# A change to a kernel

A Trainium2 kernel in raw Bass. Each change is traced through the code before it is run; then its result is given, and at the end why.

## The inputs

From the reference program:

~~~python
D_MODEL = 1024
BATCH = 1
SEQ = 1024
DEPTH = 1
DEC_BATCH = 1
DEC_SEQ = 64
PAST_LEN = 512
CHUNK = 64
D_LRU = 512
N_LRU_HEADS = 8
LRU_HEAD_DIM = D_LRU // N_LRU_HEADS
CONV_WIDTH = 4
LRU_C = 8.0
D_S5 = 512
S5_GROUP = 16
N_S5_GROUPS = D_S5 // S5_GROUP
S5_STATE = 64
D_MIX = D_LRU + D_S5
D_IN = 2 * D_LRU + D_S5
PEER_HEADS = 8
PEER_NKEYS = 128
PEER_EXPERTS = PEER_NKEYS * PEER_NKEYS
PEER_DQ = 256
PEER_TOPK = 16
PEER_BLOCK = 256
EPS = 1e-6
kernel_name = "hybrid_rglru_s5_peer_stream_step"
~~~

The reference program's inputs, by name, type and shape:

~~~text
x_prompt: float32 [1, 1024, 1024]
x_sample: float32 [1, 64, 1024]
cache_conv: float32 [1, 1, 3, 512]
state_lru: float32 [1, 1, 512]
state_s5_re: float32 [1, 1, 32, 64]
state_s5_im: float32 [1, 1, 32, 64]
c_prompt: float32 [1, 1024]
c_sample: float32 [1, 1024]
w_ada: float32 [1, 1024, 6144]
b_ada: float32 [1, 6144]
norm1: float32 [1, 1024]
norm2: float32 [1, 1024]
w_in: float32 [1, 1024, 1536]
conv_w: float32 [1, 4, 512]
conv_b: float32 [1, 512]
lru_wa: float32 [1, 8, 64, 64]
lru_ba: float32 [1, 512]
lru_wx: float32 [1, 8, 64, 64]
lru_bx: float32 [1, 512]
lru_lam: float32 [1, 512]
s5_a_re: float32 [1, 32, 64]
s5_a_im: float32 [1, 32, 64]
s5_log_dt: float32 [1, 32]
s5_b_re: float32 [1, 32, 64, 16]
s5_b_im: float32 [1, 32, 64, 16]
s5_c_re: float32 [1, 32, 16, 64]
s5_c_im: float32 [1, 32, 16, 64]
s5_d: float32 [1, 512]
s5_w_glu: float32 [1, 512, 512]
s5_b_glu: float32 [1, 512]
gn_lru: float32 [1, 512]
gn_s5: float32 [1, 512]
w_out: float32 [1, 1024, 1024]
peer_wq: float32 [1, 1024, 2048]
peer_keys: float32 [1, 8, 2, 128, 128]
peer_u: float32 [1, 16384, 1024]
peer_v: float32 [1, 16384, 1024]
norm_f: float32 [1024]
~~~

## The kernel

This version passes the check below. Parts that the changes do not touch are left out, as marked.

~~~python
from contextlib import ExitStack
import concourse.bass as bass
from concourse import mybir
F32 = mybir.dt.float32
F32R = mybir.dt.float32r
U32 = mybir.dt.uint32
ALU = mybir.AluOpType
ACT = mybir.ActivationFunctionType
AX = mybir.AxisListType
P = 128
DM = 1024
DK = DM // P
SEQ, DSEQ = 1024, 64
NT = SEQ + DSEQ
L = 8
NC, NCS = SEQ // L, DSEQ // L
# ... lines 17 to 24 left out
NTILE = 9
EPS = 1e-6
SLOTS = NC + 1 + NCS + 1
SFLAT = PAIRS * SLOTS
CHUNKS = [(0, 3, 384), (3, 3, 384), (6, 2, 320)]
NS = 4
NSC = NS * P
ND = NT - NSC
NB = ND // 64
DCHUNKS = [(0, 5, 320), (5, 4, 256)]
NROWS = P * P
STEPS = NS * P // 8
TWO_PI = 6.283185307179586
# ... lines 38 to 43 stand in the diff
for _n, _w in (("cT", 16), ("norm1", 8), ("norm2", 8), ("conv_w", 16), ("conv_b", 4), ("ba", 4), ("bx", 4),
               ("lam", 4), ("bglu", 4), ("gnl", 4), ("gns", 4), ("h0", 4), ("cache", 12), ("are", 16), ("aim", 16),
# ... lines 46 to 65 left out
WOUT, X1, MT, JUNK3 = (4416, 39200), 22272, 31488, 32512
# ... lines 67 to 69 left out
CAND, CW2, D1, D0 = 38016, 40320, 42624, 44928
TURN = (23296, 24320, 25344, 4608, 5632, 6656, 7680)
# ... lines 72 to 78 stand in the diff
        def sb(name, shape, dt=F32):
            return ctx.enter_context(nc.sbuf_tensor(name, shape, dt))
# ... lines 81 to 84 left out
        arena = sb("arena", [P, max(ARENA + NPACK, V01 + 4096)])
        def placed(name, off, n):
            return nc.alloc_sbuf_tensor_at(name, [P, n], F32, offset=base + 4 * off)
# ... lines 88 to 95 stand in the diff
        def rounded(name, off, n):
# ... lines 97 to 102 stand in the diff
        ys_buf, w1_buf = placed("ys", YS5, 4352), placed("w_out1", WOUT[1], 4096)
        w1_hi, w1_lo = rounded("w1_hi", W1H, 4096), rounded("w1_lo", WOUT[1], 4096)
        wo_hi, wo_lo = rounded("wo_hi", WOH, 4096), rounded("wo_lo", WOUT[0], 4096)
        prm = placed("prm", PRM, NPACK)
        ident = sb("ident", [P, P])
        ones = sb("ones", [P, 1])
        iota = sb("iota", [P, P])
        mcol = sb("mcol", [P, 48, 2])
        csil = sb("csil", [P, 16])
        a1 = sb("a1", [P, DK, 2])
        a2 = sb("a2", [P, DK, 2])
        s5c = sb("s5c", [P, 24, PAIRS])
        ssq = sb("ssq", [P, 4 * NTILE])
# ... lines 116 to 122 stand in the diff
        k0d = nc.dram_tensor("k0_dram", (GS, 4096), F32, kind="Internal").ap()
        yd = nc.dram_tensor("y_dram", (8, GS, 4, L, W1), F32, kind="Internal").ap()
        g2d = nc.dram_tensor("g2_dram", (P, DM), F32, kind="Internal").ap()
        x1d = nc.dram_tensor("x1_dram", (P, 9216), F32, kind="Internal").ap()
        def ar(off, n, parts=P):
            return arena[0:parts, off:off + n]
        def seg(buf, off, n, parts=P):
            return buf[0:parts, off:off + n]
# ... lines 131 to 152 left out
        def itc(a, b, n, k):
            return ar(ITR + ND * a, ND)[:, bass.ds(64 * b + n, k)]
        dots = s5c[:, 0:2, 0:8]
        acts = s5c[:, 2:4, 0:8]
        uvi = ar(UVI, 1024).bitcast(U32)
        def table_stored(eng, b):
            eng.wait_ge(s(f"table_out{b}"), 16 * ((P - 1 - b) // NTURN + 1))
# ... lines 160 to 166 stand in the diff
        S = {}
        def s(name):
            if name not in S:
                S[name] = sem(name)
            return S[name]
# ... lines 172 to 226 left out
        def modulated(eng, who, stage, dst, sc, sh):
            for q in range(3):
                for j in range(8):
# ... lines 230 to 232 left out
                    width, g = (512, 0) if q < 2 else (DSEQ, 1)
                    at = NT * j + 512 * q
                    out = dst[:, at:at + width] if dst is h2_buf else ar(dst + at, width)
                    if who == "act":
                        nc.scalar.activation(out, b[:, 0:width], ACT.Identity, bias=mcol[:, sh + j, g:g + 1],
                                scale=sc[:, j, g:g + 1]).then_inc(emptied["act"], 1)
# ... lines 239 to 242 left out
        def _(sp):
            def load(dst, src, name, n=16):
                sp.dma_start(dst, src).then_inc(s(name), n)
# ... lines 246 to 269 left out
            with nc.allow_non_contiguous_dma(reason="last rows of a channel-major buffer"):
                stage_emptied(sp, "z", 12)
                for m in range(ML):
                    sp.dma_start(O["conv_p"][:, m, :], ar(XAP + 1027 * m + 1024, 3)).then_inc(s("states_out"), 16)
                    sp.dma_start(O["conv_s"][:, m, :], ar(XAS + 67 * m + 64, 3)).then_inc(s("states_out"), 16)
            def load_mod(n):
                k, c0 = n % 8, 2048 + 2048 * (n // 8)
# ... lines 277 to 301 left out
            sp.dma_start(O["fin"], fin[:, :]).then_inc(s("states_out"), 16)
            stage_emptied(sp, "modT")
            for half in range(2):
                load((w1_buf if half else wo_buf)[:, :].rearrange("p (k n) -> p k n", k=4),
                     A["w_out"][512 * half:512 * half + 512].rearrange("(k p) n -> p k n", p=P), "w_out_in")
# ... lines 307 to 314 stand in the diff
            for t0, t1 in ((4, 7), (7, 8)):
                sp.wait_ge(s("x1_ready"), t1)
                sp.dma_start(x1d[:, 1024 * t0:1024 * t1], ar(X1 + 1024 * t0, 1024 * (t1 - t0))).then_inc(
                    s("x1_out"), 16)
            sp.wait_ge(s("x1_ready"), NTILE)
            sp.dma_start(x1d[0:DSEQ, 8192:9216], ar(X1 + 8192, 1024, DSEQ)).then_inc(s("x1_out"), 16)
            sp.wait_ge(s("x1_out"), 48)
            sp.wait_ge(s("xn2_ready"), NTILE)
# ... lines 323 to 330 left out
            def turn_table(i, first=False, last=False):
                for r in range(2 * TPH):
                    b = r % NTURN
                    sp.wait_ge(s("ut_moved"), 4 * TPH * i + 2 * r + 2)
                    sp.dma_start(u_table[bass.ds(2 * TPH * P * i + P * r, P), :], turn_buf[b][:, :]).then_inc(
# ... lines 336 to 376 left out
            def load_u(t, e):
                sp.wait_ge(s("s_bank_full"), 4 * t + 2 * e - 2)
                load(seg(u_in_buf, 1024 * e, 1024), A["ut"][bass.ds(2 * t + e, 1)].rearrange("t p n -> (t p) n"),
                     f"u_in{e}")
            def load_c(t, u):
                load(seg(c_in_buf, 1152 * u, 1152), coef[bass.ds(t, 1)].rearrange("t p b e n -> (t p) (b e n)"),
                     f"c_in{u}")
            def load_v(t, r):
                load(v_row_buf(r), A["vt"][bass.ds(t, 1)].rearrange("t p n -> (t p) n"), f"v_in{r}")
            def load_step(t, r, first=False):
# ... lines 387 to 396 stand in the diff
            for t in range(2):
# ... lines 398 to 400 left out
            load_u(2, 0)
            sp.wait_ge(s("w_weighed"), 4)
            sp.wait_ge(s("coef_rest"), 16)
            load_c(2, 0)
            load_u(2, 1)
            load_v(2, 2)
            load_step(3, 3, True)
            with sp.Fori(1, 16) as k:
# ... lines 409 to 425 stand in the diff
        def _(pool):
            nc.gpsimd.memset(ident[:, :], 0.0).then_inc(s("ident_zero"), 1)
# ... lines 428 to 478 left out
            def u_rest_of(t, e):
                o = 1024 * e
                pool.wait_ge(s(f"u_hi_ready{e}"), t + 1)
                nc.gpsimd.tensor_tensor(u_lo[:, o:o + 1024], seg(u_in_buf, o, 1024),
                                        u_hi[:, o:o + 1024].bitcast(F32), ALU.subtract).then_inc(
# ... lines 484 to 490 left out
            def gather(n, table, at):
                nc.gpsimd.indirect_dma_start(
                    out=slot(n), out_offset=None, in_=table,
                    in_offset=bass.IndirectOffsetOnAxis(ap=uvi[:, at:at + 1], axis=0)).then_inc(s(f"ring_in{n}"), 16)
            def u_row(g, p):
                if 8 * g + p >= 4:
                    pool.wait_ge(s("u_rows_done"), 8 * g + p - 3)
# ... lines 498 to 500 left out
            def v_row(g, p):
# ... lines 502 to 507 stand in the diff
            for g in range(STEPS + 1):
                for p in range(8):
                    if g < STEPS:
# ... lines 511 to 516 stand in the diff
            full = lambda ins: ins.then_inc(bank_full, 1)
# ... lines 518 to 538 left out
            def turn(stage, nd, src, srcs, ready):
                for q in range(3):
                    pe.wait_ge(s(ready), min(4 * q + 4, NTILE))
# ... lines 542 to 555 left out
            for t in range(NTILE):
                b = bank_for(pe, "us", t)
                c0, n = cols(t)
# ... lines 559 to 608 left out
            for m in range(ML):
                pe.wait_ge(s("xc_ready"), 2 * (m + 1))
                for gate, name in enumerate(("wa", "wx")):
                    for q in range(3):
                        b = bank_for(pe, "gate", 6 * m + 3 * gate + q)
                        width = CHUNKS[q][2]
# ... lines 615 to 620 left out
            for i in range(6):
                both = [(bank_for(pe, "y", 2 * i + e), y_groups(2 * i + e)) for e in range(2)]
                for b, groups in both:
                    for n, g in enumerate(groups):
                        mm(b[:, W1 * n:W1 * n + W1], tt[:, g, :], ut[:, g, :], start=n == 0, stop=False,
                           skip_group_check=True)
                ends = []
                for n in range(len(both[0][1])):
                    for r in range(2):
                        ends = []
                        for b, groups in both:
                            lo, pair = 64 * (groups[n] % 2), groups[n] // 2
                            ends.append(mm(b[:, W1 * n:W1 * n + W1], oc[r][lo:lo + 64, pair, GS:GS + P],
                                           st[r][lo:lo + 64, pair, 0:W1], start=False, stop=r == 1,
                                           skip_group_check=True))
# ... lines 636 to 662 left out
            def token_sums(half):
                for t in range(NTILE):
                    c0, n = cols(t)
# ... lines 666 to 689 left out
            for t in range(NTILE):
                c0, n = cols(t)
# ... lines 692 to 725 left out
            def query(hd, hb, i, c, q, of=0, tiles=(), first=False):
# ... lines 727 to 729 left out
                k0, nk, width = CHUNKS[q]
# ... lines 731 to 739 left out
            def key_scores(hd, c, first=False):
# ... lines 741 to 745 left out
                for t in range(NTILE):
                    c0, n = cols(t)
# ... lines 748 to 814 left out
            ph = [v[:, :].rearrange("p (k n) -> p k n", k=8) for v in (h_hi, h_lo)]
            def scores(t, j, first=False, b0=0):
                e, q = j // 2, j % 2
                c0, nb, width = DCHUNKS[q]
                w = [v[:, 1024 * e:1024 * e + 1024].rearrange("p (k n) -> p k n", k=8) for v in (u_hi, u_lo)]
# ... lines 820 to 840 stand in the diff
                g = 2 * k + (r // 2 - 1)
                for j in range(4):
                    scores(4 * k + r, j)
                    if u == 0 and j == 0:
# ... lines 845 to 850 stand in the diff
            for j in range(4):
                scores(0, j, True)
            for j in range(4):
                scores(1, j, True, b0=4)
# ... lines 855 to 858 left out
                    turn_step(k, r)
# ... lines 860 to 876 stand in the diff
            done = lambda ins: ins.then_inc(emptied["act"], 1)
            act.wait_ge(s("params_in"), 32)
            av(csil[:, :], par("cT"), ACT.Sigmoid).then_inc(s("csig_ready"), 1)
            av(s5c[:, 0, :], par("ldt"), ACT.Exp).then_inc(s("s5_dt_ready"), 1)
            act.wait_ge(s("s5_lrdt_ready"), 1)
            av(s5c[:, 3, :], s5c[:, 1, :], ACT.Exp).then_inc(s("s5_mag_ready"), 1)
            av(s5c[:, 4, :], s5c[:, 1, :], ACT.Exp, scale=float(L)).then_inc(s("s5_mag_ready"), 1)
            act.wait_ge(s("lam_steps"), 1)
            av(lrc[:, 4:8], lrc[:, 0:4], ACT.Exp, scale=-1.0).then_inc(s("lam_from_act"), 1)
            act.wait_ge(s("lam_steps"), 2)
            av(lrc[:, 12:16], lrc[:, 8:12], ACT.Ln).then_inc(s("lam_from_act"), 1)
            for f in range(2):
                act.wait_ge(s("phase_ready"), f + 1)
                av(s5c[:, 8 + 4 * f, :], s5c[:, 7 + 4 * f, :], ACT.Sin).then_inc(s("sin_ready"), 1)
                av(s5c[:, 9 + 4 * f, :], s5c[:, 7 + 4 * f, :], ACT.Sin, scale=0.5).then_inc(s("sin_ready"), 1)
# ... lines 892 to 894 left out
            act.wait_ge(s("x_in"), 32)
            for t in range(NTILE):
# ... lines 897 to 899 left out
                av(ar(JUNK0, 1024, n), ar(X0 + 1024 * t, 1024, n), ACT.Square, accum_out=ssq[0:n, t:t + 1]).then_inc(
                    s("ssq1"), 1)
            act.wait_ge(s("mean_squares_ready"), 2)
            av(ssq[:, 18:26], ssq[:, 9:17], ACT.Sqrt).then_inc(s("roots_ready"), 1)
            av(ssq[0:DSEQ, 26:27], ssq[0:DSEQ, 17:18], ACT.Sqrt).then_inc(s("roots_ready"), 1)
# ... lines 905 to 948 left out
            for m in range(ML):
                for gate, (dst, bias) in enumerate(((RG, "ba"), (IG, "bx"))):
                    for q in range(3):
                        b = filled(act, "gate", 6 * m + 3 * gate + q)
                        width = CHUNKS[q][2]
# ... lines 954 to 1035 left out
            def head_moves(h, first, last=False):
# ... lines 1037 to 1039 left out
                def q_move(c, q):
                    act.wait_ge(s("q_full"), 3 * (2 * h + c) + q + 1)
                    width = CHUNKS[q][2]
# ... lines 1043 to 1084 left out
            for a in range(3):
                for q in range(2):
                    act.wait_ge(s("picksT_full"), 2 * a + q + 1)
                    width = (512, DSEQ)[q]
# ... lines 1089 to 1092 left out
            def u_first(t, e, raw=None, first=False):
# ... lines 1094 to 1097 left out
                nc.scalar.copy(u_hi[:, 1024 * e:1024 * e + 1024],
                               seg(u_in_buf, 1024 * e, 1024) if raw is None else ar(raw, 1024)).then_inc(
                    s(f"u_hi_ready{e}"), 1)
            def first_rows(b, g):
# ... lines 1102 to 1107 left out
                av(rows, rows, ACT.Relu, scale=-1.0, bias=ones[:, :]).then_inc(s("i1_rows_ready"), 1)
            def move_block(b, buf, fresh=False, first=False, last=False):
# ... lines 1110 to 1115 left out
                for g in range(8):
                    act.wait_ge(s("c_full"), 8 * b + g + 1)
                    for half in range(2):
                        n0 = 8 * g + 4 * half
                        nc.scalar.copy(out[:, :, n0:n0 + 4],
                                       ps[2 * (g % 4) + half][:, :].rearrange("p (i n) -> p i n", n=4)).then_inc(
# ... lines 1122 to 1127 left out
            move_block(1, 1, fresh=True)
            with act.Fori(1, NB // 2) as i:
# ... lines 1130 to 1135 stand in the diff
                for j in range(4):
                    c0, nb, width = DCHUNKS[j % 2]
                    o = 1152 * r + ND * (j // 2) + 64 * c0
                    act.wait_ge(s("s_bank_full"), 4 * t + j + 1)
# ... lines 1140 to 1150 stand in the diff
                act.dma_start(*last_coefs(t0, t1)).then_inc(s(name), 16)
            act.wait_ge(s("c_moved"), 16 * NB)
            store_last(0, 2, "coef_first")
            act.wait_ge(s("s_bank_full"), 2)
            u_first(1, 0, U1P)
            act.wait_ge(s("coef_out1"), 16 * (NB // 2))
            for r in range(4):
                act_step(r, r, first=r == 0, early=True, b0=4 * (r == 1))
            with act.Fori(1, 15) as k:
                for r in range(4):
# ... lines 1161 to 1188 stand in the diff
        @block.vector
        def _(dve):
            V = nc.vector
            chain = [0]
            def link(ins):
                chain[0] += 1
                ins.then_inc(s("dve_chain"), 1)
                dve.wait_ge(s("dve_chain"), chain[0])
            def tt(o, a, b, op):
                return V.tensor_tensor(o, a, b, op)
            def ts(o, a, x, y, op0, op1=None):
                return V.tensor_scalar(o, a, x, y, op0, op1) if op1 is not None else V.tensor_scalar(o, a, x, None, op0)
            done = lambda ins: ins.then_inc(emptied["dve"], 1)
            C = lambda i: s5c[:, i, :]
# ... lines 1203 to 1210 left out
            ts(lrc[:, 8:12], lrc[:, 4:8], 1.0, None, ALU.add).then_inc(s("lam_steps"), 1)
# ... lines 1212 to 1224 left out
            for f in range(2):
                ph, t = C(7 + 4 * f), C(5)
# ... lines 1227 to 1451 left out
            for m in range(ML + 1):
                if m == 1:
                    dve.wait_ge(s("g2_out"), 16)
                    V.tensor_copy(w1_hi[:, :], w1_buf[:, :]).then_inc(s("wo_split"), 1)
                if m == 2:
                    dve.wait_ge(s("wo_split"), 3)
                    tt(w1_lo[:, :], w1_buf[:, :], w1_hi[:, :].bitcast(F32), ALU.subtract).then_inc(s("wo_split"), 1)
# ... lines 1459 to 1477 left out
            def normed(t):
                n = cols(t)[1]
                ts(ar(xn2_at(t), 1024, n), ar(X1 + 1024 * t, 1024, n), rms3[0:n, 20 + t:21 + t], None,
                   ALU.mult).then_inc(s("xn2_ready"), 1)
            def split_tile(t):
                c0, n = cols(t)
                part = lambda v: v[:, :].rearrange("p (k n) -> p k n", k=4)[:, :, c0:c0 + n]
                link(V.tensor_copy(part(ys_hi), part(ys_buf)))
# ... lines 1486 to 1492 stand in the diff
                    split_tile(t + 2)
                n, g = cols(t)[1], t // 8
                for nh in range(2):
                    m0, m1 = ar(MT + 512 * nh, 512, n), ar(X1 + 1024 * t + 512 * nh, 512, n)
# ... lines 1497 to 1509 left out
                if t == 5:
                    dve.wait_ge(s("ssq3"), 4)
                    ts(rms3[:, 10:14], rms3[:, 0:4], 1.0 / DM, EPS, ALU.mult, ALU.add).then_inc(
                        s("mean_squares_ready"), 1)
                if t == 6:
                    dve.wait_ge(s("roots_ready"), 5)
# ... lines 1516 to 1519 left out
            dve.wait_ge(s("ssq3"), NTILE)
            ts(rms3[:, 14:18], rms3[:, 4:8], 1.0 / DM, EPS, ALU.mult, ALU.add).then_inc(s("mean_squares_ready"), 1)
            ts(rms3[0:DSEQ, 18:19], rms3[0:DSEQ, 8:9], 1.0 / DM, EPS, ALU.mult, ALU.add).then_inc(
                s("mean_squares_ready"), 1)
            dve.wait_ge(s("roots_ready"), 7)
# ... lines 1525 to 1654 left out
            tt(h_lo[:, :].rearrange("p (k n) -> p k n", k=8),
               seg(h2_buf, 0, 8704).rearrange("p (k n) -> p k n", k=8)[:, :, NSC:NT],
               h_hi[:, :].rearrange("p (k n) -> p k n", k=8).bitcast(F32), ALU.subtract).then_inc(s("h_split"), 1)
# ... lines 1658 to 1678 left out
            dve.wait_ge(s("h_rows_ready"), 2 * NS)
            def dot(g, u, p):
                dve.wait_ge(s(f"ring_in{2 * (p % 4)}"), 32 * g + 16 * (p // 4) + 16)
                row = slot(2 * (p % 4))
                V.scalar_tensor_tensor(out=row, in0=row, scalar=1.0, in1=h_rows[:, bass.ds(1024 * tile_of[0], 1024)],
                                       op0=ALU.mult, op1=ALU.mult, accum_out=dots[:, u, p:p + 1]).then_inc(
                    s("u_rows_done"), 1)
            def weights_of(g, u):
                dve.wait_ge(s("acts_ready"), g + 1)
                tt(acts[:, u, :], acts[:, u, :], gates[:, bass.ds(8 * g, 8)], ALU.mult).then_inc(s("pick_weights"), 1)
# ... lines 1689 to 1706 stand in the diff
                dve.wait_ge(s(f"u_hi_ready{e}"), t + 1)
                tt(u_lo[:, o:o + 1024], seg(u_in_buf, o, 1024) if raw is None else ar(raw, 1024),
                   u_hi[:, o:o + 1024].bitcast(F32),
                   ALU.subtract).then_inc(s(f"u_lo_ready{e}"), 1)
            def weigh(k, r, j):
                t, u, e, (c0, nb, width) = 4 * k + r, r % 2, j // 2, DCHUNKS[j % 2]
                if j == 0:
                    dve.wait_ge(s(f"c_in{u}"), 32 * k + 16 * (r // 2) + 16)
                dve.wait_ge(s("s_gelu"), 4 * t + j + 1)
# ... lines 1716 to 1733 stand in the diff
                        u_rest(t + 1, 0)
            tile_of = [0, 0]
            for p in range(8):
                dot(0, 0, p)
                if p == 4:
                    u_rest(1, 0, U1P)
# ... lines 1740 to 1749 stand in the diff
                add_row(0, 0, p, True)
                if p > 3:
# ... lines 1752 to 1757 stand in the diff
            with dve.Fori(1, 4) as k:
                for r in range(4):
                    dve_step(k, r)
# ... lines 1761 to 1767 stand in the diff
            for r in range(4):
                dve_step(15, r, last=r == 3)
# ... lines 1770 to 1814 stand in the diff
                s("mean_squares_ready"), 1)
# ... lines 1816 to 1823 stand in the diff
_OUTS = {"yp": (P, L, DM), "ys": (DSEQ, DM), "conv_p": (P, ML, 3), "conv_s": (P, ML, 3), "fin": (P, 72)}
def kernel(**inputs):
# ... lines 1826 to 1867 left out
    A, O, arrays = {}, {}, {}
    for name, shape in _ROWS.items():
        arrays[f"in_{name}"] = np.ascontiguousarray(data[name])
        assert arrays[f"in_{name}"].shape == shape, (name, arrays[f"in_{name}"].shape)
        A[name] = nc.dram_tensor(f"in_{name}", shape, F32, kind="ExternalInput").ap()
    for name, shape in _OUTS.items():
        O[name] = nc.dram_tensor(f"out_{name}", shape, F32, kind="ExternalOutput").ap()
    trunk(nc, A, O)
    r = run(nc, [arrays], core_ids=[0]).results[0]
    yp = r["out_yp"].reshape(1, SEQ, DM)
    ys = r["out_ys"].reshape(L, NCS, DM).transpose(1, 0, 2).reshape(1, DSEQ, DM)
# ... lines 1879 to 1885 left out
~~~

## The check

Each version is built for the chip and then run in the instruction-level simulator with its race detector on. The run must end, and the outputs must be finite and agree with the reference within bounds. A version can fail by a data race, a semaphore race, a deadlock, NaN or inf, wrong values, a read of memory that it has not written, or a refusal by the build. The simulator fills memory that was never written with NaN and refuses most reads of bytes that still belong to an earlier tile.

## Change 1, to the kernel above

~~~diff
--- before.py
+++ after.py
@@ -38,6 +38,8 @@
 MAGIC = 12582912.0
 NEG = -3.0e38
 NLINK = 20
+BACK = {4: 0, 5: 2, 6: 4, 7: 6, 8: 0}
+LAST = (0, 1, 2, 4, 5, 3, 6, 7, 8)
 NCAND = 4 * 16 + 12 * 4
 PACK = {}
 _at = 0
@@ -72,7 +74,8 @@
 NTURN, TPH = 7, 14
 HHI, HLO, RING, UR, UH, YSP, GATE, UVI, HROW = 0, 4608, 9216, 17408, 19456, 21504, 25600, 26112, 27136
 PQ, CB, ITR = 9216, 31232, 23552
-V23, YB, WR, CBD, V01, U1P = 31232, 35328, 39936, 44544, 47616, 21504
+V23, YB, VH3, WH, WR, CBD, V01, U1P = 31232, 35328, 37888, 38912, 41216, 45824, 48128, 21504
+VH012, YF = 22528, (41216, 45824)
 XL, NF, JUNK4, G2L = 0, 17408, 18432, 19456
 def trunk(nc, A, O):
     with ExitStack() as ctx:
@@ -88,8 +91,10 @@
         h2_buf, wq_buf = placed("h2", H2T, 8704), placed("wq", WQ, 4096)
         turn_buf = [placed(f"u_turn{b}", at, 1024) for b, at in enumerate(TURN)]
         u_in_buf, c_in_buf = placed("u_raw", UR, 2048), placed("c_raw", CBD, 2304)
-        w_in_buf, y_sum_buf = placed("w", WR, 4608), placed("y_sum", YB, 4608)
-        ring_buf, h_rows, y_rows = placed("ring", RING, 8192), placed("h_rows", HROW, 4096), placed("y_rows", YSP, 4096)
+        w_in_buf, y_sum_buf = placed("w", WR, 4608), placed("y_sum", YB, 2560)
+        ring_buf, h_rows = placed("ring", RING, 8192), placed("h_rows", HROW, 4096)
+        y_rows = placed("y_rows", YSP, 1024)
+        v_bufs = [placed("v_rows01", V01, 4096), placed("v_rows23", V23, 4096)]
         gates = placed("gates", GATE, 512)
         x1_buf, norm_f_buf = placed("x1", XL, 9216), placed("norm_f", NF, 1024)
         square_buf, g2_buf = placed("square", JUNK4, 1024), placed("g2_row", G2L, 1024)
@@ -97,6 +102,10 @@
             return nc.alloc_sbuf_tensor_at(name, [P, n], F32R, offset=base + 4 * off)
         h_hi, h_lo = rounded("h_hi", HHI, 4608), rounded("h_lo", HLO, 4608)
         u_hi, u_lo = rounded("u_hi", UH, 2048), rounded("u_lo", UR, 2048)
+        v_hi = [rounded(f"v_hi{r}", VH012 + 1024 * r if r < 3 else VH3, 1024) for r in range(4)]
+        v_lo = [rounded(f"v_lo{r}", (V01 if r < 2 else V23) + 2048 * (r % 2), 1024) for r in range(4)]
+        w_hi = [rounded(f"w_hi{r}", WH + ND * ((r + 2) % 4), ND) for r in range(4)]
+        w_lo = [rounded(f"w_lo{r}", WR + 1152 * r, ND) for r in range(4)]
         yl_hi, yl_lo = rounded("yl_hi", YLH, 4352), rounded("yl_lo", YL, 4352)
         yl_buf, wo_buf = placed("yl", YL, 4352), placed("w_out0", WOUT[0], 4096)
         ys_hi, ys_lo = rounded("ys_hi", SQ[1], 4352), rounded("ys_lo", YS5, 4352)
@@ -116,7 +125,7 @@
         lrc = sb("lrc", [P, 24])
         fin = sb("fin", [P, 72])
         rms3 = sb("rms3", [P, 30])
-        rms4 = sb("rms4", [P, 30])
+        rms4 = rms3
         ps = [ctx.enter_context(nc.psum_tensor(f"ps{i}", [P, 512], F32)) for i in range(8)]
         coef = nc.dram_tensor("coef_dram", (64, P, NB, 2, 64), F32, kind="Internal").ap()
         u_table = nc.dram_tensor("u_table", (NROWS, DM), F32, kind="Internal").ap()
@@ -160,7 +169,11 @@
         def slot(n):
             return seg(ring_buf, 1024 * n, 1024)
         def v_row_buf(r):
-            return ar((V01 if r < 2 else V23) + 2048 * (r % 2), 2048)
+            return seg(v_bufs[r // 2], 2048 * (r % 2), 2048)
+        def y_tile(t):
+            return y_rows[:, :] if t == 0 else seg(h_rows, 1024 * (t - 1), 1024)
+        def y_full(d):
+            return ar(YF[d // 4] + ND * (d % 4), ND)
         def last_coefs(t0, t1):
             return (coef[t0:t1, :, NB - 1, :, :].rearrange("g p e n -> p g (e n)"),
                     ar(CB + P * t0, P * (t1 - t0)).rearrange("p (g n) -> p g n", n=P))
@@ -307,8 +320,8 @@
             stage_emptied(sp, "g1")
             sp.dma_start(g2d, ar(G2B, 1024)).then_inc(s("g2_out"), 16)
             sp.wait_ge(s("ys5_ready"), ML)
-            load(ar(X1, 8192).rearrange("p (k d) -> p k d", k=8), A["xp"], "x_again_in")
-            load(ar(X1 + 8192, 1024, DSEQ), A["xs"], "x_again_in")
+            load(ar(X1, 8192).rearrange("p (k d) -> p k d", k=8), A["xp"], "x_in")
+            load(ar(X1 + 8192, 1024, DSEQ), A["xs"], "x_in")
             sp.wait_ge(s("g2_out"), 16)
             sp.wait_ge(s("x1_ready"), 4)
             sp.dma_start(x1d[:, 0:4096], ar(X1, 4096)).then_inc(s("x1_first_out"), 16)
@@ -387,10 +400,13 @@
                 load_u(t, 0)
                 sp.wait_ge(s("w_weighed"), 4 * t - 4)
                 load_c(t, r % 2)
-                load_u(t, 1)
+                if r % 2 == 0:
+                    load_u(t, 1)
                 if not first:
                     sp.wait_ge(s("v_bank_full"), 8 * t - 8 * (r % 2) - 16)
                 load_v(t, r)
+                if r % 2:
+                    load_u(t, 1)
             sp.wait_ge(s("coef_out0"), 16 * (NB // 2))
             sp.wait_ge(s("coef_out1"), 16 * (NB // 2))
             sp.wait_ge(s("coef_first"), 16)
@@ -409,17 +425,18 @@
                 for r in range(4):
                     load_step(4 * k + r, r)
             sp.wait_ge(s("s_bank_full"), 4 * 64 - 2)
-            load(seg(g2_buf, 0, 1024), g2d, "g2_back")
-            load(seg(norm_f_buf, 0, 1024), A["norm_f"], "norm_f_in")
+            load(seg(g2_buf, 0, 1024), g2d, "g2_out")
+            load(seg(norm_f_buf, 0, 1024), A["norm_f"], "params_in")
             sp.wait_ge(s("s_bank_full"), 4 * 64)
             load(seg(x1_buf, 0, 3072), x1d[:, 0:3072], "x1_back")
             load(seg(x1_buf, 3072, 5120), x1d[:, 3072:8192], "v_in0")
             load(seg(x1_buf, 8192, 1024, DSEQ), x1d[0:DSEQ, 8192:9216], "v_in0")
-            for t in range(8):
-                sp.wait_ge(s("y_ready"), t + 1)
-                sp.dma_start(O["yp"][:, t, :], seg(x1_buf, 1024 * t, 1024)).then_inc(s("y_out"), 16)
-            sp.wait_ge(s("y_ready"), 9)
-            sp.dma_start(O["ys"], seg(x1_buf, 8192, 1024, DSEQ)).then_inc(s("y_out"), 16)
+            for i, t in enumerate(LAST):
+                sp.wait_ge(s("y_ready"), i + 1)
+                if t < 8:
+                    sp.dma_start(O["yp"][:, t, :], seg(x1_buf, 1024 * t, 1024)).then_inc(s("y_out"), 16)
+                else:
+                    sp.dma_start(O["ys"], seg(x1_buf, 8192, 1024, DSEQ)).then_inc(s("y_out"), 16)
             sp.wait_ge(s("y_out"), 16 * 9)
             sp.wait_ge(s("states_out"), 16 * 9)
         @block.gpsimd
@@ -502,6 +519,11 @@
                 if 8 * g + p >= 4:
                     pool.wait_ge(s("v_rows_done"), 8 * g + p - 3)
                 gather(2 * (p % 4) + 1, v_table, 16 * g + 8 + p)
+            def v_rest(t):
+                r = t % 4
+                pool.wait_ge(s("v_hi_ready"), t + 1)
+                nc.gpsimd.tensor_tensor(v_lo[r][:, :], v_row_buf(r)[:, 0:1024], v_hi[r][:, :].bitcast(F32),
+                                        ALU.subtract).then_inc(s("v_lo_ready"), 1)
             pool.wait_ge(s("indices_ready"), 1)
             for b in range(NTURN):
                 table_stored(pool, b)
@@ -511,6 +533,18 @@
                         u_row(g, p)
                     if g > 0:
                         v_row(g - 1, p)
+                    if g % 2 and p == 6:
+                        v_rest(g - 1)
+                    if g and g % 2 == 0 and p == 0:
+                        v_rest(g - 1)
+            pool.wait_ge(s("g2_out"), 32)
+            pool.wait_ge(s("x1_back"), 16)
+            for t in range(NS - 1):
+                pool.wait_ge(s("v_rows_done"), P * (t + 1))
+                x = seg(x1_buf, 1024 * t, 1024)
+                nc.gpsimd.tensor_tensor(y_tile(t), y_tile(t), g2_buf[:, :], ALU.mult).then_inc(s("x2_first"), 1)
+                pool.wait_ge(s("x2_first"), 2 * t + 1)
+                nc.gpsimd.tensor_tensor(x, y_tile(t), x, ALU.add).then_inc(s("x2_first"), 1)
         @block.tensor
         def _(pe):
             mm = nc.tensor.matmul
@@ -820,21 +854,28 @@
                 if q == 0:
                     pe.wait_ge(s(f"u_lo_ready{e}"), t + 1)
                 if not first:
-                    pe.wait_ge(s("s_gelu"), 4 * t + j - 3)
+                    pe.wait_ge(s("s_gelu"), 4 * t + j - 1)
                 for k in range(8):
                     for n, (a, b) in enumerate(parts):
-                        last = mm(ps[b0 + j][:, 0:width], w[a][:, k, :], ph[b][:, k, 64 * c0:64 * c0 + width],
+                        last = mm(ps[b0 + j if first else j % 2][:, 0:width], w[a][:, k, :], ph[b][:, k, 64 * c0:64 * c0 + width],
                                   start=k == 0 and n == 0, stop=k == 7 and n == 2)
                 last.then_inc(s("s_bank_full"), 1)
             def values(g, wp, m, first=False):
-                d, (c0, nb, width) = m // 2, DCHUNKS[m % 2]
-                if not (first and m < 4):
-                    pe.wait_ge(s("y_added"), 16 * g + m - 3)
-                for n in range(4):
-                    r, e = 2 * wp + n // 2, n % 2
-                    ow = 2304 * wp + 1152 * (n // 2) + ND * e + 64 * c0
-                    last = mm(ps[4 + m % 4][:, 0:width], v_row_buf(r)[:, 1024 * e + P * d:1024 * e + P * d + P],
-                              seg(w_in_buf, ow, width), start=n == 0, stop=n == 3)
+                d, q, (c0, nb, width) = m // 2, m % 2, DCHUNKS[m % 2]
+                if q == 0:
+                    out, begin = ps[2 + d % 2][:, 0:width], True
+                    if not (first and d < 2):
+                        pe.wait_ge(s("y_added"), 8 * g + d - 1)
+                else:
+                    out, begin = ps[4 + d // 2][:, width * (d % 2):width * (d % 2) + width], first and d % 2 == 0
+                for r in (2 * wp, 2 * wp + 1):
+                    for i, (v, w) in enumerate(((v_hi, w_hi), (v_lo, w_hi), (v_hi, w_lo))):
+                        mm(out, v[r][:, P * d:P * d + P], w[r][:, 64 * c0:64 * c0 + width],
+                           start=begin and r % 2 == 0 and i == 0, stop=False, skip_group_check=True)
+                for r in (2 * wp, 2 * wp + 1):
+                    last = mm(out, v_row_buf(r)[:, 1024 + P * d:1024 + P * d + P],
+                              seg(w_in_buf, 1152 * r + ND + 64 * c0, width), start=False, stop=r % 2 == 1,
+                              skip_group_check=True)
                 last.then_inc(s("v_bank_full"), 1)
             def turn_step(k, r, first=False):
                 wp, u = 1 - r // 2, r % 2
@@ -845,6 +886,8 @@
                         for n in range(2):
                             pe.wait_ge(s(f"v_in{2 * wp + n}"), 16 * k + 16 * (r // 2))
                         pe.wait_ge(s("w_weighed"), 16 * k + 8 * (r // 2))
+                        pe.wait_ge(s("v_lo_ready"), 4 * k + 2 * (r // 2))
+                        pe.wait_ge(s("w_lo_ready"), 8 * k + 4 * (r // 2))
                     for m in (8 * u + 2 * j, 8 * u + 2 * j + 1):
                         values(g, wp, m, first)
             pe.wait_ge(s("h_split"), 2)
@@ -860,17 +903,30 @@
             for n in range(2, 4):
                 pe.wait_ge(s(f"v_in{n}"), 16 * 16)
             pe.wait_ge(s("w_weighed"), 4 * 64)
-            for m in range(16):
-                values(31, 1, m)
-            pe.wait_ge(s("y_scaled"), 8)
-            for t in range(NS, NTILE):
+            pe.wait_ge(s("v_lo_ready"), 64)
+            pe.wait_ge(s("w_lo_ready"), 2 * 64)
+            def turn_back(t):
                 c0, n = cols(t)
-                if t >= NS + 4:
-                    pe.wait_ge(s("x2_done"), t - 3)
                 for d in range(8):
-                    last = nc.tensor.transpose(ps[2 * (t % 4) + d // 4][0:n, P * (d % 4):P * (d % 4) + P],
-                                               seg(y_sum_buf, ND * d + c0 - NSC, n), ident[:, :])
+                    last = nc.tensor.transpose(ps[BACK[t] + d // 4][0:n, P * (d % 4):P * (d % 4) + P],
+                                               y_full(d)[:, c0 - NSC:c0 - NSC + n], ident[:, :])
                 last.then_inc(s("yT_full"), 1)
+            for d in range(8):
+                values(31, 1, 2 * d)
+            for d in range(8):
+                values(31, 1, 2 * d + 1)
+                if d == 3:
+                    pe.wait_ge(s("s_gelu"), 4 * 64)
+                    pe.wait_ge(s("y_scaled"), 8)
+                    turn_back(4)
+                if d == 5:
+                    pe.wait_ge(s("y_added"), 8 * 32)
+                    turn_back(5)
+            pe.wait_ge(s("y_scaled"), 16)
+            turn_back(6)
+            turn_back(7)
+            pe.wait_ge(s("x2_done"), 1)
+            turn_back(8)
         @block.scalar
         def _(act):
             av = nc.scalar.activation
@@ -1130,6 +1186,14 @@
                 move_block(2 * i, 0)
                 move_block(2 * i + 1, 1)
             move_block(NB - 1, 0, last=True)
+            def v_first(t, r, half):
+                act.wait_ge(s(f"v_in{r}"), 4 * (t - r) + 16)
+                nc.scalar.copy(v_hi[r][:, :], v_row_buf(r)[:, 0:1024]).then_inc(s("v_hi_ready"), 1)
+            def w_first(t, r, q):
+                c0, nb, width = DCHUNKS[q]
+                act.wait_ge(s("w_weighed"), 4 * t + q + 1)
+                nc.scalar.copy(w_hi[r][:, 64 * c0:64 * c0 + width],
+                               seg(w_in_buf, 1152 * r + 64 * c0, width)).then_inc(s("w_hi_ready"), 1)
             def act_step(t, r, first=False, early=False, last=False, b0=0):
                 if r % 2 == 0 and not early:
                     act.wait_ge(s("v_bank_full"), 8 * t - 16)
@@ -1140,11 +1204,24 @@
                     av(seg(w_in_buf, o, width), ps[b0 + j][:, 0:width], ACT.Gelu_apprx_tanh).then_inc(s("s_gelu"), 1)
                     if j == 0 and not (early and r < 2):
                         u_first(t, 1)
+                    if j == 0 and r % 2 and not (early and r < 2):
+                        v_first(t - 1, r - 1, r // 2)
+                    if j == 1 and r % 2 and not (early and r < 2):
+                        v_first(t, r, r // 2)
                     if j == 3 and first:
                         act.wait_ge(s("s_bank_full"), 4)
                         u_first(1, 1, U1P + 1024)
+                    if j in (1, 2) and not (early and r < 2):
+                        w_first(t, r, j - 1)
                     if j == 2 and not (first or last):
                         u_first(t + 1, 0)
+                if early and r == 1:
+                    act.wait_ge(s("u_lo_ready1"), 2)
+                    v_first(0, 0, 0)
+                    v_first(1, 1, 0)
+                if early and r < 2:
+                    for q in range(2):
+                        w_first(t, r, q)
                 act.wait_ge(s("u_rows_done"), 8 * t + 8)
                 av(acts[:, r % 2, :], dots[:, r % 2, :], ACT.Gelu_apprx_tanh).then_inc(s("acts_ready"), 1)
             def store_last(t0, t1, name):
@@ -1161,28 +1238,39 @@
                     act_step(4 * k + r, r)
             for r in range(4):
                 act_step(60 + r, r, last=r == 3)
-            def square_of(t):
+            def square_of(i):
+                t = LAST[i]
                 n = cols(t)[1]
-                act.wait_ge(s("x2_done"), t + 1)
-                if t:
-                    act.wait_ge(s("ssq4"), t)
+                if i < 3:
+                    act.wait_ge(s("x2_first"), 2 * i + 2)
+                else:
+                    act.wait_ge(s("x2_done"), i - 2)
+                if i:
+                    act.wait_ge(s("ssq4"), i)
                 else:
                     act.wait_ge(s("ssq3"), NTILE)
                 av(seg(square_buf, 0, 1024, n), seg(x1_buf, 1024 * t, 1024, n), ACT.Square,
-                   accum_out=rms4[0:n, t:t + 1]).then_inc(s("ssq4"), 1)
+                   accum_out=rms4[0:n, i:i + 1]).then_inc(s("ssq4"), 1)
+            act.wait_ge(s("v_bank_full"), 16 * 31)
+            act.wait_ge(s("w_weighed"), 4 * 64)
             for d in range(8):
-                act.wait_ge(s("y_added"), 16 * 31 + 2 * d + 2)
-                for g, (c0, n) in enumerate(((0, SEQ - NSC), (SEQ - NSC, DSEQ))):
-                    y = seg(y_sum_buf, ND * d + c0, n)
-                    last = av(y, y, ACT.Identity, scale=mcol[:, 40 + d, g:g + 1])
+                act.wait_ge(s("y_added"), 8 * 31 + d + 1)
+                av(y_full(d)[:, 0:320], seg(y_sum_buf, 320 * d, 320), ACT.Identity,
+                   scale=mcol[:, 40 + d, 0:1]).then_inc(s("y_scaled"), 1)
+            for d in range(8):
+                act.wait_ge(s("v_bank_full"), 16 * 31 + 8 + d + 1)
+                b = ps[4 + d // 2][:, 256 * (d % 2):256 * (d % 2) + 256]
+                for g, c0, c1 in ((0, 0, 192), (1, 192, 256)):
+                    last = av(y_full(d)[:, 320 + c0:320 + c1], b[:, c0:c1], ACT.Identity,
+                              scale=mcol[:, 40 + d, g:g + 1])
                 last.then_inc(s("y_scaled"), 1)
-                if 1 <= d < NS:
-                    square_of(d - 1)
-                if d == 5:
+                if d in (0, 1, 2):
+                    square_of(d)
+                if d == 4:
                     act.wait_ge(s("mean_squares_ready"), 8)
                     av(rms4[:, 20:23], rms4[:, 10:13], ACT.Sqrt).then_inc(s("roots_ready"), 1)
-            for t in range(NS - 1, NTILE):
-                square_of(t)
+            for i in range(3, NTILE):
+                square_of(i)
             act.wait_ge(s("mean_squares_ready"), 10)
             av(rms4[:, 23:28], rms4[:, 13:18], ACT.Sqrt).then_inc(s("roots_ready"), 1)
             av(rms4[0:DSEQ, 28:29], rms4[0:DSEQ, 18:19], ACT.Sqrt).then_inc(s("roots_ready"), 1)
@@ -1486,7 +1574,7 @@
                 tt(part(ys_lo), part(ys_buf), part(ys_hi).bitcast(F32), ALU.subtract).then_inc(s("yl_split"), 1)
             split_tile(0)
             split_tile(1)
-            dve.wait_ge(s("x_again_in"), 32)
+            dve.wait_ge(s("x_in"), 64)
             stage_emptied(dve, "g1")
             for t in range(NTILE):
                 if t + 2 < NTILE:
@@ -1689,18 +1777,20 @@
                 dve.wait_ge(s("pick_weights"), g + 1)
             def add_row(g, u, p, first=False):
                 dve.wait_ge(s(f"ring_in{2 * (p % 4) + 1}"), 32 * g + 16 * (p // 4) + 16)
-                if not (first and p == 0):
-                    dve.wait_ge(s("v_rows_done"), 8 * g + p)
-                y = y_rows[:, bass.ds(1024 * tile_of[1], 1024)]
+                y = y_tile(tile_of[1])
+                if first and p == 0:
+                    dve.wait_ge(s("u_rows_done"), P * tile_of[1] + 8)
+                    ts(y, slot(2 * (p % 4) + 1), acts[:, u, p:p + 1], None, ALU.mult).then_inc(s("v_rows_done"), 1)
+                    return
+                dve.wait_ge(s("v_rows_done"), 8 * g + p)
                 V.scalar_tensor_tensor(out=y, in0=slot(2 * (p % 4) + 1), scalar=acts[:, u, p:p + 1], in1=y,
                                        op0=ALU.mult, op1=ALU.add).then_inc(s("v_rows_done"), 1)
-            def add_up(t, m, first=False):
-                c0, nb, width = DCHUNKS[m % 2]
-                dve.wait_ge(s("v_bank_full"), 16 * t + m + 1)
+            def add_up(t, d, first=False, last=False):
+                dve.wait_ge(s("v_bank_full"), 16 * t + (d if last else 2 * d) + 1)
                 if not first:
-                    dve.wait_ge(s("y_added"), 16 * t + m - 15)
-                y = seg(y_sum_buf, ND * (m // 2) + 64 * c0, width)
-                v = ps[4 + m % 4][:, 0:width]
+                    dve.wait_ge(s("y_added"), 8 * t + d - 7)
+                y = seg(y_sum_buf, 320 * d, 320)
+                v = ps[2 + d % 2][:, 0:320]
                 (V.tensor_copy(y, v) if first else tt(y, v, y, ALU.add)).then_inc(s("y_added"), 1)
             def u_rest(t, e, raw=None):
                 o = 1024 * e
@@ -1716,18 +1806,26 @@
                 w = seg(w_in_buf, 1152 * r + ND * e + 64 * c0, width).rearrange("p (b n) -> p b n", n=64)
                 c = seg(c_in_buf, 1152 * u, 1152).rearrange("p (b e n) -> p b e n", b=NB, e=2)[:, c0:c0 + nb, e, :]
                 tt(w, w, c, ALU.mult).then_inc(s("w_weighed"), 1)
-            def dve_step(k, r, early=False, last=False):
+            def w_rest(k, r, q):
+                c0, nb, width = DCHUNKS[q]
+                dve.wait_ge(s("w_hi_ready"), 8 * k + 2 * r + q + 1)
+                tt(w_lo[r][:, 64 * c0:64 * c0 + width], seg(w_in_buf, 1152 * r + 64 * c0, width),
+                   w_hi[r][:, 64 * c0:64 * c0 + width].bitcast(F32), ALU.subtract).then_inc(s("w_lo_ready"), 1)
+            def dve_step(k, r, early=False, last=False, new_tile=False):
                 t, u = 4 * k + r, r % 2
                 g = 2 * k + (r // 2 - 1)
                 for j in range(4):
                     weigh(k, r, j)
                     if j == 0:
                         weights_of(t - 1, 1 - u)
+                    if j > 1:
+                        w_rest(k, r, j - 2)
                     for n in range(2):
                         p = 2 * j + n
                         dot(t, u, p)
-                        add_up(g, 8 * u + p, early)
-                        add_row(t - 1, 1 - u, p)
+                        if n == 0:
+                            add_up(g, 4 * u + j, early)
+                        add_row(t - 1, 1 - u, p, new_tile)
                     if j == 0:
                         u_rest(t, 1)
                     if j == 2 and not last:
@@ -1740,10 +1838,9 @@
             for j in range(4):
                 weigh(0, 0, j)
             u_rest(1, 1, U1P + 1024)
-            for e in range(2):
-                dve.wait_ge(s(f"u_lo_ready{e}"), 2)
-            V.memset(y_rows[:, :], 0.0).then_inc(s("y_clear"), 1)
-            dve.wait_ge(s("y_clear"), 1)
+            dve.wait_ge(s("u_lo_ready0"), 2)
+            for q in range(2):
+                w_rest(0, 0, q)
             weights_of(0, 0)
             for p in range(8):
                 dot(1, 1, p)
@@ -1752,6 +1849,8 @@
                     weigh(0, 1, p - 4)
                 if p == 6:
                     u_rest(2, 0)
+            for q in range(2):
+                w_rest(0, 1, q)
             dve.wait_ge(s("coef_rest"), 16)
             for r in range(2, 4):
                 dve_step(0, r, early=True)
@@ -1761,7 +1860,7 @@
             for s4 in range(1, NS):
                 for r in range(4):
                     tile_of = [s4, s4 if r else s4 - 1]
-                    dve_step(4 * s4, r)
+                    dve_step(4 * s4, r, new_tile=r == 1)
                 with dve.Fori(4 * s4 + 1, 4 * s4 + (4 if s4 < NS - 1 else 3)) as k:
                     for r in range(4):
                         dve_step(k, r)
@@ -1770,45 +1869,42 @@
             weights_of(63, 1)
             def sparse_sum(t):
                 dve.wait_ge(s("v_rows_done"), P * (t + 1))
-                y = seg(y_rows, 1024 * t, 1024)
+                y = y_tile(t)
                 link(tt(y, y, g2_buf[:, :], ALU.mult))
                 x = seg(x1_buf, 1024 * t, 1024)
                 tt(x, y, x, ALU.add).then_inc(s("x2_done"), 1)
-            def scaled_out(t):
+            def scaled_out(i):
+                t = LAST[i]
                 n = cols(t)[1]
                 x = seg(x1_buf, 1024 * t, 1024, n)
-                V.scalar_tensor_tensor(out=x, in0=x, scalar=rms4[0:n, 20 + t:21 + t], in1=seg(norm_f_buf, 0, 1024, n),
+                V.scalar_tensor_tensor(out=x, in0=x, scalar=rms4[0:n, 20 + i:21 + i], in1=seg(norm_f_buf, 0, 1024, n),
                                        op0=ALU.mult, op1=ALU.mult).then_inc(s("y_ready"), 1)
-            for m in range(16):
-                add_up(31, m)
-                if m == 3:
-                    dve.wait_ge(s("g2_back"), 16)
-                    dve.wait_ge(s("x1_back"), 16)
-                if m in (3, 5, 7):
-                    sparse_sum((m - 3) // 2)
-                if m >= 8:
-                    add_row(63, 1, m - 8)
-                if m == 10:
-                    dve.wait_ge(s("ssq4"), NS - 1)
-                    ts(rms4[:, 10:13], rms4[:, 0:3], 1.0 / DM, EPS, ALU.mult, ALU.add).then_inc(
-                        s("mean_squares_ready"), 1)
-                if m == 13:
-                    dve.wait_ge(s("roots_ready"), 8)
-                    link(V.reciprocal(rms4[:, 20:23], rms4[:, 20:23]))
-                    dve.wait_ge(s("norm_f_in"), 16)
-                if m >= 13:
-                    scaled_out(m - 13)
-            dve.wait_ge(s("v_in0"), 16 * 16 + 32)
-            sparse_sum(NS - 1)
-            for t in range(NS, NTILE):
+            def dense_sum(t):
                 n = cols(t)[1]
-                dve.wait_ge(s("yT_full"), t - NS + 1)
+                dve.wait_ge(s("yT_full"), (4, 5, 6, 7, 8).index(t) + 1)
                 for half in range(2):
                     x = seg(x1_buf, 1024 * t + 512 * half, 512, n)
-                    last = tt(x, ps[2 * (t % 4) + half][0:n, :], x, ALU.add)
+                    last = tt(x, ps[BACK[t] + half][0:n, :], x, ALU.add)
                     if half == 0:
                         link(last)
                 last.then_inc(s("x2_done"), 1)
+            for d in range(8):
+                add_up(31, d, last=True)
+                add_row(63, 1, d)
+            dve.wait_ge(s("ssq4"), 3)
+            ts(rms4[:, 10:13], rms4[:, 0:3], 1.0 / DM, EPS, ALU.mult, ALU.add).then_inc(s("mean_squares_ready"), 1)
+            dve.wait_ge(s("v_in0"), 16 * 16 + 32)
+            dense_sum(4)
+            dve.wait_ge(s("roots_ready"), 8)
+            link(V.reciprocal(rms4[:, 20:23], rms4[:, 20:23]))
+            dve.wait_ge(s("params_in"), 48)
+            for i in range(3):
+                scaled_out(i)
+            dense_sum(5)
+            dve.wait_ge(s("g2_out"), 32)
+            sparse_sum(NS - 1)
+            for t in (6, 7, 8):
+                dense_sum(t)
             dve.wait_ge(s("ssq4"), NTILE)
             ts(rms4[:, 13:18], rms4[:, 3:8], 1.0 / DM, EPS, ALU.mult, ALU.add).then_inc(s("mean_squares_ready"), 1)
             ts(rms4[0:DSEQ, 18:19], rms4[0:DSEQ, 8:9], 1.0 / DM, EPS, ALU.mult, ALU.add).then_inc(
@@ -1816,8 +1912,8 @@
             dve.wait_ge(s("roots_ready"), 10)
             link(V.reciprocal(rms4[:, 23:28], rms4[:, 23:28]))
             link(V.reciprocal(rms4[0:DSEQ, 28:29], rms4[0:DSEQ, 28:29]))
-            for t in range(NS - 1, NTILE):
-                scaled_out(t)
+            for i in range(3, NTILE):
+                scaled_out(i)
 _ROWS = {"pack": (P, NPACK), "b_ada": (2, 6 * DM), "ddiag": (GS, DL), "w_ada": (DM, 6 * DM), "xp": (P, L, DM),
          "xs": (DSEQ, DM), "w_in": (DM, DIN), "w_glu": (DL, DL), "w_out": (DM, DM), "keys": (P, 2048),
          "wq": (HEADS, P, 2048), "ut": (P, P, DM), "vt": (64, P, 2048), "norm_f": (P, DM)}
~~~

### Trace

1. The diff in order.
- Constants: BACK, LAST. The map gains VH3=37888, WH=38912, WR=41216, CBD=45824, V01=48128, VH012=22528 and YF.
- Buffers: y_sum shrinks to 2560 words and y_rows to 1024. New names are v_hi, v_lo, w_hi, w_lo and v_bufs. `rms4 = rms3`.
- Helpers y_tile and y_full are added; v_row_buf goes through v_bufs.
- load_step orders the second u half after v for odd r. Stores follow LAST.
- Pool: v_rest, and three sparse sums that raise x2_first.
- PE: scores move to `ps[b0 + j if first else j % 2]` with wait `4 * t + j - 1`. values uses banks 2,3 (q=0) and 4 to 7 (q=1). The tail is rewritten with turn_back.
- ACT: v_first and w_first; y scaling reads y_sum and banks 4 to 7; square_of follows LAST.
- DVE: add_row starts each tile, add_up covers 320 columns of `ps[2 + d % 2]`, w_rest and dense_sum are new, the memset is gone.

2. Space. The arena is at least 52224 words, or 208896 B. The printed small tensors are 128+1+128+96+16+16+16+384+36+24+72+30 = 947 words (PAIRS taken as 16), 3788 B. The sum is 212684 B against about 212,800 B (224 KiB less the 16 KiB scratch and small reserves). It fits by about 100 B; lines 81 to 84 and any padding are unseen.

3. Overlaps in the step phase, in words. y_rows is 21504..22528, v_hi0..2 is 22528..25600, then gates at 25600, h_rows 27136..31232, v_rows23 31232..35328, y_sum 35328..37888, v_hi3 to 38912, w_hi to 41216, w to 45824, c_raw to 48128, v_rows01 to 52224. These are disjoint. U1P covers 21504..23552, so it overlaps y_rows and v_hi0. ACT waits `u_lo_ready1` >= 2 before `v_first(0, 0, 0)`, and DVE waits `u_lo_ready0` >= 2 before add_row. Both readers of each half are then done.

4. Do w_hi, v_hi3 or y_sum overwrite CB (two buffers, 31232..39424 and 39424..47616) before it is stored? w_hi0 is at 40064 and w_hi1 at 40640, both in the second buffer; ACT waits `coef_out1` >= 16 * (NB // 2) before its first step, so that buffer is stored by then. w_hi2 and w_hi3 need w_weighed of t=2 and 3, which DVE gives only after `coef_rest` >= 16. y_sum is first written after that same wait. v_hi3 follows the load of v_in3, which SP issues after its own coef_rest wait. Closed.

5. Reused semaphores. x_in is waited at 32 and then 64, with the second pair of loads much later. g2_out reaches 16 before the store's readers and 32 from the reload. v_in0 gets 16 loads (256), then 32 more, and its wait is 288. The new loads come after s_bank_full 256; PE's `scores(63, 3)` needs s_gelu 254, hence ACT past step 61, and `v_first(60, 0, 0)` with its wait of 256 lies in step 61. Whether params_in has other users is in left-out lines.

6. Value banks in the first trip. `scores(0, j, True)` writes banks 0..3 and `scores(1, j, True, b0=4)` writes banks 4..7. turn_step(0, 2) starts with `scores(2, 0)`, which waits s_gelu >= 7. `values` m=1 writes ps[4], which held t=1 j=0, the fifth gelu. Bank 7 is reached at d=6, in the r=3 step, past a wait of at least 8. Even m uses ps[2] and ps[3], read by t=0 gelus 3 and 4. The start flag falls once per bank in 4..7 (`first and d % 2 == 0`), and the second half finds clear bits and overwrites, as the Trainium skill's page "PSUM — Partial Sum Buffer" describes. Closed.

7. Do reader and writer of a score bank agree? The writer for a step with first=False is `ps[... j % 2]`: j=0,1,2,3 go to banks 0,1,0,1. The reader, a context line in act_step, stays `av(seg(w_in_buf, o, width), ps[b0 + j][:, 0:width], ACT.Gelu_apprx_tanh)`. The calls give `b0=4 * (r == 1)` for the first four steps and the default 0 later. For t=0 it reads banks 0..3 and for t=1 banks 4..7, both correct. For t=2, b0=0, j=2 reads ps[2], but `scores(2, 2)` wrote ps[0]. j=3 reads ps[3], but the scores lie in ps[1]. The left-out lines above lie before the loop body's printed wait, and nothing between names another b0 per j.

8. What orders that read of ps[2]? ACT passes `act.wait_ge(s("s_bank_full"), 4 * t + j + 1)` at 11, when `scores(2, 2)` ends. PE, on the same step with u=0 and j=2, goes straight on to `for m in (8 * u + 2 * j, 8 * u + 2 * j + 1)`, m = 4, 5. For m=4, d=2, so `out = ps[2 + d % 2]` is ps[2] with begin True. Its only wait is `y_added` >= 8*0+2-1 = 1, which DVE gives after reading ps[2] for d=0. That increment says nothing of ACT's gelu number 11. PE's next s_gelu wait, 10 in `scores(2, 3)`, stands after the write and does not cover gelu 11 either.

9. Could DVE's y_added carry ACT's read? add_up(0, 0) in dve_step(0, 2) follows `weigh(0, 2, 0)`, which waits s_gelu >= 9, short of 11. add_up(0, 1) is behind weigh j=1, s_gelu >= 10, also short. So ACT's read of ps[2] and PE's write there have no order. Two engines in one bank and quadrant collide even on reads, by the same PSUM page.

10. The same mismatch in a middle trip, t=30: ACT reads ps[2] at j=2 after s_bank_full 123, while PE runs values with d even onto ps[2]. It repeats at each later step, r=3 included (u=1, j=2: m=12, d=6, ps[2]). Were the order lucky, Gelu would take value partial sums for scores and the expert outputs would be wrong.

11. The remaining places. y_full lies on w rows 0,1 and c_raw; ACT waits v_bank_full 496 and w_weighed 256, so the readers of wp=0 and of c_raw are done. PE's transposes of banks 0..3 wait s_gelu 256 and y_scaled 8; banks 4,5 wait y_scaled 16. x2_first reaches 6, and square_of waits 2i+2. The removed memset is replaced by the `ts` write at p=0, which waits u_rows_done for h_rows reuse.

12. Weighing. The allocation margin is narrow but positive on the printed sum. The score bank mismatch is met at t=2, near the start of the expert loop, on every schedule, because no semaphore links the pair. The same place also gives wrong numbers, but those show only at the output comparison, after the detector. The forecast is a data race on PSUM bank 2 between ACT's gelu read and PE's value matmul.

Verdict before the run: it fails with a data race (chance of passing: 4 in 100).

### Result

The version failed with a data race.

~~~text
PsumBankConflict: PSUM bank conflict (core 0): Activation READ(ps2) and the earlier PE WRITE(ps2) both use PSUM bank 2, partitions 0-31, and nothing orders them: the earlier instruction is PE instruction #3898 and engine Activation is only synchronized with PE instructions through #3890.
Prior Instruction I-9585 :  PE Matmult out=[dt.float32@ps2_set:[[512, 128], [1, 320]]] in=[dt.float32@w_60_set+1728:[[4608, 128], [1, 320]], dt.float32@v_rows01_65_set+3328:[[4096, 128], [1, 128]]] start_tensor_calc=False stop_tensor_calc=True tile_size=(128, 128) tile_position=(0, 0)  update:S[v_bank_full]++1
Current Instruction I-12493 : ACT Activation wait:S[s_bank_full]>=11 out=[dt.float32@w_60_set+2880:[[4608, 128], [1, 320]]] in=[dt.float32@ps2_set:[[512, 128], [1, 320]], 0, 1, 0] func=ActivationFunctionType.Gelu_apprx_tanh  update:S[s_gelu]++1
~~~

## Trying a fix

Steps 7 and 8 found it: I-12493 waits s_bank_full 11 and reads ps2; I-9585, #3898, is m=4's last matmul there. The reader needs the writer's j % 2. Likewise the tail scales one half of banks 4 to 7 while PE fills the other; it must await both.

~~~diff
--- before.py
+++ after.py
@@ -1202,5 +1202,6 @@
                     o = 1152 * r + ND * (j // 2) + 64 * c0
                     act.wait_ge(s("s_bank_full"), 4 * t + j + 1)
-                    av(seg(w_in_buf, o, width), ps[b0 + j][:, 0:width], ACT.Gelu_apprx_tanh).then_inc(s("s_gelu"), 1)
+                    av(seg(w_in_buf, o, width), ps[b0 + j if early and r < 2 else j % 2][:, 0:width],
+                       ACT.Gelu_apprx_tanh).then_inc(s("s_gelu"), 1)
                     if j == 0 and not (early and r < 2):
                         u_first(t, 1)
@@ -1259,5 +1260,5 @@
                    scale=mcol[:, 40 + d, 0:1]).then_inc(s("y_scaled"), 1)
             for d in range(8):
-                act.wait_ge(s("v_bank_full"), 16 * 31 + 8 + d + 1)
+                act.wait_ge(s("v_bank_full"), 16 * 31 + 8 + 2 * (d // 2) + 2)
                 b = ps[4 + d // 2][:, 256 * (d % 2):256 * (d % 2) + 256]
                 for g, c0, c1 in ((0, 0, 192), (1, 192, 256)):
~~~

Gelu then reads banks 0 and 1, whose reuse `4 * t + j - 1` already guards. The tail waits become 506, 508, 510 and 512; PE's stop after d=3 comes at 508 and needs only the first eight y_scaled, so no cycle closes. Nothing is allocated. The risk is a further fault behind the early stop, in left-out lines or in the new split and tail code, which had never been run to the end. Chance of passing: 77 in 100.

The patched version passed the check.

The pass confirms that both patched lines build, end and give right values together; nothing was run on a chip. It cures the fault. The tail hunk was not tested alone, so its need is argued, not proven. It gives up the overlap of one half's scaling with the other half's matmuls. The forecast's "needs only the first eight y_scaled" leaves out that the stop also waits `s_gelu` 4 * 64; ACT raises those counts before any y_scaled, so no cycle comes of it.

## Why change 1 failed

The deciding rule, the message's own, is that two engines that use one PSUM bank on the same 32-partition quadrant (here bank 2, partitions 0-31) need an order between them. Before the change, `scores` and gelu shared `ps[b0 + j]`, while `values` kept to `ps[4 + m % 4]`, outside the banks of every step after the first two.

The Trainium skill's page "PSUM — Partial Sum Buffer" says such accesses at once raise `PSUM_COLLISION` and spoil reads. Even without overlap in time, gelu would take value sums for scores (not run).

The trace in hindsight. The forecast was right. Steps 7 and 8 decided it, naming the exact pair: gelu 11 on ps[2] against m=4, d=2. The result agrees with step 9, which found no order carried through DVE.

Step 11 missed a second race. In the tail ACT waits 16*31+8+d+1, which is 505 for d=0, and reads half of ps[4]; PE goes on to d=1 in the other half of ps[4] with no wait for ACT. The patched version waits 506 for that pair and so lacks this fault; the old wait was not run past the first fault.

Step 2 assumed PAIRS is 16 and rested on left-out lines; step 5 left other users of `params_in` to unseen lines.

To carry over. When a change moves a producer to other PSUM banks, evaluate the bank index in every reader for each step kind. Where two results share a bank on the same partitions, check that every matmul into that bank is ordered before or after the read, not only those of the reader's own half.
